# Seven-product (Winograd-Strassen) form extended from the gate/up projection to most of the SwiGLU down projection, with new DRAM staging, operand slots and pool lifetimes in the FFN

A Trainium2 kernel in Tile, reviewed for correctness before it was run.

## The reference

~~~python
import jax, jax.numpy as jnp
from jax import lax
import numpy as np
D_MODEL = 1024
BATCH = 1
SEQ = 1024
DEPTH = 2
DEC_BATCH = 8
DEC_SEQ = 1
PAST_LEN = 1024
PAGE_SIZE = 128
N_A_LAYERS = DEPTH // 2
N_B_LAYERS = DEPTH - N_A_LAYERS
CONV_WIDTH = 3
HEAD_DIM = 64
N_HEADS = D_MODEL // HEAD_DIM
N_KV_HEADS = N_HEADS // 4
GROUP = N_HEADS // N_KV_HEADS
WINDOW = 128
D_FF = -(-8 * D_MODEL // (3 * 256)) * 256
ROPE_THETA = 10000.0
EPS = 1e-6
kernel_name = "yoco_shortconv_swa_sink_decoder_step"
def rmsnorm(x, g):
    xf = x.astype(jnp.float32)
    inv = lax.rsqrt(jnp.mean(xf * xf, axis=-1, keepdims=True) + EPS)
    return (xf * inv).astype(x.dtype) * g
def rope(x, pos):
    half = HEAD_DIM // 2
    freqs = ROPE_THETA ** (-jnp.arange(half, dtype=jnp.float32) / half)
    ang = pos.astype(jnp.float32)[:, None] * freqs[None, :]
    cos = jnp.cos(ang)[:, None, :].astype(x.dtype)
    sin = jnp.sin(ang)[:, None, :].astype(x.dtype)
    x1, x2 = x[..., :half], x[..., half:]
    return jnp.concatenate([x1 * cos - x2 * sin, x2 * cos + x1 * sin], axis=-1)
def short_conv(h, prefix, w_in, conv_w, w_out):
    b, c, xv = jnp.split(h @ w_in, 3, axis=-1)
    u = c * xv
    u_ext = jnp.concatenate([prefix.astype(u.dtype), u], axis=1)
    L = h.shape[1]
    y = conv_w[0] * u_ext[:, 0:L]
    for j in range(1, CONV_WIDTH):
        y = y + conv_w[j] * u_ext[:, j:j + L]
    return (b * y) @ w_out, u_ext[:, -(CONV_WIDTH - 1):]
def swiglu(h, w_gu, w_down):
    g, u = jnp.split(h @ w_gu, 2, axis=-1)
    return (jax.nn.silu(g) * u) @ w_down
def window_attention(q, k, v, sinks, prefix_valid):
    N, Lq = q.shape[0], q.shape[1]
    Lk = k.shape[1]
    qg = q.reshape(N, Lq, N_KV_HEADS, GROUP, HEAD_DIM)
    s = jnp.einsum('nqkgd,nskd->nkgqs', qg, k).astype(jnp.float32) * (HEAD_DIM ** -0.5)
    a = jnp.arange(Lq)[:, None]
    bidx = jnp.arange(Lk)[None, :]
    band = (bidx > a) & (bidx <= a + WINDOW)
    valid = band[None] & ((bidx >= WINDOW)[None] | prefix_valid[:, None, None])
    s = jnp.where(valid[:, None, None], s, -jnp.inf)
    sink = sinks.astype(jnp.float32).reshape(1, N_KV_HEADS, GROUP, 1, 1)
    m = jnp.maximum(jnp.max(s, axis=-1, keepdims=True), sink)
    p = jnp.exp(s - m)
    denom = jnp.sum(p, axis=-1, keepdims=True) + jnp.exp(sink - m)
    o = jnp.einsum('nkgqs,nskd->nqkgd', (p / denom).astype(v.dtype), v)
    return o.reshape(N, Lq, N_HEADS * HEAD_DIM)
def trunk(x, pos, conv_prefix, k_prefix, v_prefix,
          norm_a, w_in_a, conv_w, w_out_a,
          norm_kv, w_kv,
          norm_b, w_q, w_o, sinks,
          norm_ffn, w_gu, w_down, norm_final):
    N, L = x.shape[0], x.shape[1]
    conv_states = []
    for l in range(N_A_LAYERS):
        out, st = short_conv(rmsnorm(x, norm_a[l]), conv_prefix[l], w_in_a[l], conv_w[l], w_out_a[l])
        x = x + out
        x = x + swiglu(rmsnorm(x, norm_ffn[l]), w_gu[l], w_down[l])
        conv_states.append(st)
    conv_states = jnp.stack(conv_states, axis=0)
    k, v = jnp.split(rmsnorm(x, norm_kv) @ w_kv, 2, axis=-1)
    k = rope(k.reshape(N, L, N_KV_HEADS, HEAD_DIM), pos)
    v = v.reshape(N, L, N_KV_HEADS, HEAD_DIM)
    if k_prefix is None:
        nblk = L // WINDOW
        zpad = jnp.zeros((N, WINDOW, N_KV_HEADS, HEAD_DIM), k.dtype)
        def band_keys(t):
            prev = jnp.concatenate([zpad, t[:, :-WINDOW]], axis=1).reshape(N * nblk, WINDOW, N_KV_HEADS, HEAD_DIM)
            cur = t.reshape(N * nblk, WINDOW, N_KV_HEADS, HEAD_DIM)
            return jnp.concatenate([prev, cur], axis=1)
        kb, vb = band_keys(k), band_keys(v)
        prefix_valid = jnp.tile(jnp.arange(nblk) > 0, N)
        k_win, v_win = k[:, -WINDOW:], v[:, -WINDOW:]
    else:
        kb = jnp.concatenate([k_prefix.astype(k.dtype), k], axis=1)
        vb = jnp.concatenate([v_prefix.astype(v.dtype), v], axis=1)
        prefix_valid = jnp.ones((N,), dtype=bool)
        k_win, v_win = kb[:, -WINDOW:], vb[:, -WINDOW:]
    for l in range(N_B_LAYERS):
        h = rmsnorm(x, norm_b[l])
        q = rope((h @ w_q[l]).reshape(N, L, N_HEADS, HEAD_DIM), pos)
        if k_prefix is None:
            qb = q.reshape(N * (L // WINDOW), WINDOW, N_HEADS, HEAD_DIM)
            o = window_attention(qb, kb, vb, sinks[l], prefix_valid).reshape(N, L, N_HEADS * HEAD_DIM)
        else:
            o = window_attention(q, kb, vb, sinks[l], prefix_valid)
        x = x + o @ w_o[l]
        li = N_A_LAYERS + l
        x = x + swiglu(rmsnorm(x, norm_ffn[li]), w_gu[li], w_down[li])
    return rmsnorm(x, norm_final), conv_states, k_win, v_win
def setup_inputs(seed: int = 0) -> dict:
    key = jax.random.key(seed)
    ks = jax.random.split(key, 24)
    f32 = jnp.float32
    D = D_MODEL
    def nrm(k, shape, scale):
        return jax.random.normal(k, shape, f32) * scale
    def gain(k, shape):
        return 1.0 + 0.05 * jax.random.normal(k, shape, f32)
    return {
        "x_prompt": nrm(ks[0], (BATCH, SEQ, D), 1.0),
        "x_sample": nrm(ks[1], (DEC_BATCH, DEC_SEQ, D), 1.0),
        "cache_conv": nrm(ks[2], (N_A_LAYERS, DEC_BATCH, CONV_WIDTH - 1, D), 1.0),
        "cache_k": nrm(ks[3], (DEC_BATCH, WINDOW, N_KV_HEADS, HEAD_DIM), 1.0),
        "cache_v": nrm(ks[4], (DEC_BATCH, WINDOW, N_KV_HEADS, HEAD_DIM), 1.0),
        "norm_a": gain(ks[5], (N_A_LAYERS, D)),
        "w_in_a": nrm(ks[6], (N_A_LAYERS, D, 3 * D), D ** -0.5),
        "conv_w": nrm(ks[7], (N_A_LAYERS, CONV_WIDTH, D), CONV_WIDTH ** -0.5),
        "w_out_a": nrm(ks[8], (N_A_LAYERS, D, D), D ** -0.5),
        "norm_kv": gain(ks[9], (D,)),
        "w_kv": nrm(ks[10], (D, 2 * N_KV_HEADS * HEAD_DIM), D ** -0.5),
        "norm_b": gain(ks[11], (N_B_LAYERS, D)),
        "w_q": nrm(ks[12], (N_B_LAYERS, D, N_HEADS * HEAD_DIM), D ** -0.5),
        "w_o": nrm(ks[13], (N_B_LAYERS, N_HEADS * HEAD_DIM, D), (N_HEADS * HEAD_DIM) ** -0.5),
        "sinks": nrm(ks[14], (N_B_LAYERS, N_HEADS), 0.5),
        "norm_ffn": gain(ks[15], (DEPTH, D)),
        "w_gu": nrm(ks[16], (DEPTH, D, 2 * D_FF), D ** -0.5),
        "w_down": nrm(ks[17], (DEPTH, D_FF, D), D_FF ** -0.5),
        "norm_final": gain(ks[18], (D,)),
    }
def reference(x_prompt, x_sample, cache_conv, cache_k, cache_v,
              norm_a, w_in_a, conv_w, w_out_a, norm_kv, w_kv,
              norm_b, w_q, w_o, sinks, norm_ffn, w_gu, w_down, norm_final):
    B, L = x_prompt.shape[0], x_prompt.shape[1]
    S = x_sample.shape[1]
    pos_prompt = jnp.arange(L, dtype=jnp.int32)
    pos_sample = PAST_LEN + jnp.arange(S, dtype=jnp.int32)
    conv_zero = jnp.zeros((N_A_LAYERS, B, CONV_WIDTH - 1, D_MODEL), x_prompt.dtype)
    y_prompt, conv_prompt, k_win_prompt, v_win_prompt = trunk(
        x_prompt, pos_prompt, conv_zero, None, None,
        norm_a, w_in_a, conv_w, w_out_a, norm_kv, w_kv,
        norm_b, w_q, w_o, sinks, norm_ffn, w_gu, w_down, norm_final)
    y_sample, conv_sample, k_win_sample, v_win_sample = trunk(
        x_sample, pos_sample, cache_conv, cache_k, cache_v,
        norm_a, w_in_a, conv_w, w_out_a, norm_kv, w_kv,
        norm_b, w_q, w_o, sinks, norm_ffn, w_gu, w_down, norm_final)
    return (y_prompt, y_sample, conv_prompt, k_win_prompt, v_win_prompt, conv_sample, k_win_sample, v_win_sample)
_drawn_inputs = setup_inputs
def setup_inputs(seed=0):
    import zlib
    import numpy as np
    out = dict(_drawn_inputs(seed))
    spreads = {}
    factors = {'norm_b': 8.0, 'sinks': 30.143}
    for name, (base, spread) in spreads.items():
        noise = np.random.default_rng([zlib.crc32(name.encode()), seed]).standard_normal(out[name].shape)
        drawn = base * np.exp(spread * noise) if base else spread * noise
        out[name] = __import__('jax').numpy.asarray(drawn.astype(out[name].dtype))
    for name, factor in factors.items():
        out[name] = (out[name] * factor).astype(out[name].dtype)
    return out
~~~

## The kernel before

This version passed the check below.

Parts that the change does not touch are left out, as marked.

~~~python
from contextlib import ExitStack
from functools import partial
import numpy as np
import concourse.bass as bass
import concourse.tile as tile
from concourse import mybir
from concourse._compat import with_exitstack
F32 = mybir.dt.float32
F32R = mybir.dt.float32r
I32 = mybir.dt.int32
AF = mybir.ActivationFunctionType
ALU = mybir.AluOpType
AX = mybir.AxisListType
P = 128
D = 1024
NC = D // P
SEQ = 1024
NS = 8
T = SEQ + NS
DFF = 2816
NJ = DFF // P
W = 128
NKV = 4
HD = 64
EPS = 1e-6
MAGIC = 1597463007.0
NEG = -3.0e38
TT = [(0, 384), (384, 768), (768, T)]
TH = T // 2
TS = TH // 2
FT = [(i * TS, (i + 1) * TS) for i in range(4)]
NP = NJ // 2
CONV_ROUNDS = [(0, 4), (4, 8)]
HID = [c for m in range(NP) for c in (m, m + NP)]
FFN_ROUNDS = [(0, 4), (4, 8), (8, 12), (12, 16), (16, 18), (18, 22)]
S_GAIN = 0
S_CONVW = 48
S_SINK = 72
S_SROW = 88
S_NEG = 89
S_N = 90
C_ID, C_ONE, C_MU, C_MC, C_MP = range(5)
@with_exitstack
def trunk_kernel(ctx, tc, A):
    nc = tc.nc
    V, S, G, PE, Q = nc.vector, nc.scalar, nc.gpsimd, nc.tensor, nc.sync
    const = ctx.enter_context(tc.tile_pool(name="const", bufs=1))
    nt = ctx.enter_context(tc.tile_pool(name="nt", bufs=2))
    wp = ctx.enter_context(tc.tile_pool(name="wp", bufs=3))
    dr = ctx.enter_context(tc.tile_pool(name="dr", bufs=1, space=bass.MemoryType.DRAM))
    xd = dr.tile([P, NC, T], F32, name="xd")
    hd = dr.tile([NJ, P, 2, T], F32, name="hd")
    x = const.tile([P, NC, T], F32, name="x")
    Hh = const.tile([P, NC, T], F32R, name="Hh")
    Hl = const.tile([P, NC, T], F32R, name="Hl")
    cst = const.tile([P, 5, P], F32, name="cst")
    sm = const.tile([P, S_N], F32, name="sm")
    inv = const.tile([P, T], F32, name="inv")
    inv_tok = const.tile([P, len(TT), 4], F32, name="inv_tok")
    ident = cst[:, C_ID, :]
    ones = cst[:, C_ONE, :]
    never = sm[:, None, S_NEG : S_NEG + 1]
    def bc(ap, n):
        return ap[:, None, :].broadcast_to([P, n, P])
    def gain(i, k):
        return sm[:, S_GAIN + i * NC + k : S_GAIN + i * NC + k + 1]
    def fetch(src, n):
        raw = wp.tile([P, 1024], F32, name="wraw", bufs=3)
        Q.dma_start(raw[:, :n], src)
        return raw
    def load_w(src, n, lo=V, rows=None, raw=None, parts=1):
        raw = fetch(src, n) if raw is None else raw
        wh = wp.tile([P, 1024], F32R, name="wh", bufs=4)
        wl = wp.tile([P, 1024], F32R, name="wl", bufs=4)
        if rows is not None:
            gi, k0, nk = rows
            g = sm[:, S_GAIN + gi * NC + k0 : S_GAIN + gi * NC + k0 + nk]
            r3 = raw[:, :n].rearrange("p (k c) -> p k c", k=nk)
            G.tensor_tensor(
                r3, r3, g[:, :, None].broadcast_to([P, nk, n // nk]), op=ALU.mult
            )
        for i in range(parts):
            c = slice(i * n // parts, (i + 1) * n // parts)
            S.activation(wh[:, c], raw[:, c], AF.Copy)
            lo.tensor_tensor(wl[:, c], raw[:, c], wh[:, c].bitcast(F32), op=ALU.subtract)
        return wh, wl
    pools = []
    def mm_tile():
        pool, pairs = pools[-1]
        if pairs:
            return pool.tile([P, 2, 512], F32, name="mm2")[:, 0]
        return pool.tile([P, 512], F32, name="mm")
    pending = []
    def later(groups, fn):
        if groups:
            pending.append([groups, fn])
        else:
            fn()
    def tick():
        for p in pending:
            p[0] -= 1
        while pending and pending[0][0] <= 0:
            pending.pop(0)[1]()
    def mm3(out, wh, wl, col0, xs, part=None):
        n = len(xs)
        for i in range(n) if part is None else part:
            xh, xl = xs[i]
            c = slice(col0 + i * P, col0 + (i + 1) * P)
            PE.matmul(out, wh[:, c], xh, start=i == 0, stop=False)
            PE.matmul(out, wh[:, c], xl, start=False, stop=False)
            PE.matmul(out, wl[:, c], xh, start=False, stop=i == n - 1)
        if i == n - 1:
            tick()
    def h_chunks(a, b):
        return [(Hh[:, k, a:b], Hl[:, k, a:b]) for k in range(NC)]
    def split(hi, lo, src, eng=V):
        S.activation(hi, src, AF.Copy)
        eng.tensor_tensor(lo, src, hi.bitcast(F32), op=ALU.subtract)
    def new_acc():
        return nt.tile([P, 384], F32, name="acc")
    def sq_acc(acc, k, a, b, eng=None):
        w = b - a
        xc = x[:, k, a:b]
        sq = acc if k == 0 else nt.tile([P, 384], F32, name="sq")
        if eng is None:
            S.activation(sq[:, :w], xc, AF.Square)
        else:
            eng.tensor_tensor(sq[:, :w], xc, xc, op=ALU.mult)
        if k:
            G.tensor_tensor(acc[:, :w], acc[:, :w], sq[:, :w], op=ALU.add)
    def token_blocks(w):
        nb = w // P
        at = [(t * P, t * P, P) for t in range(nb)]
        if w % P:
            at.append((w - P, nb * P, w % P))
        return at
    def rms_tokens(acc, w, y):
        at = token_blocks(w)
        n = len(at)
        ps = mm_tile()
        for t, (o, _, _) in enumerate(at):
            PE.matmul(ps[:, t : t + 1], acc[:, o : o + P], ones[:, 0:1], start=True, stop=True)
        st = nt.tile([P, 3, 4], F32, name="nst", bufs=1)
        v, z = st[:, 0, :n], st[:, 1, :n]
        y = st[:, 2, :n] if y is None else y[:, :n]
        V.tensor_scalar(v, ps[:, :n], 1.0 / D, EPS, op0=ALU.mult, op1=ALU.add)
        V.tensor_scalar(
            y.bitcast(I32), v.bitcast(I32), -0.5, MAGIC, op0=ALU.mult, op1=ALU.add
        )
        for _ in range(3):
            V.tensor_tensor(z, y, y, op=ALU.mult)
            V.scalar_tensor_tensor(z, z, -0.5, v, op0=ALU.mult, op1=ALU.mult)
            V.scalar_tensor_tensor(y, z, 1.5, y, op0=ALU.add, op1=ALU.mult)
        dg = nt.tile([P, 384], F32, name="dg", bufs=1)
        for t, (_, c, m) in enumerate(at):
# ... lines 156 to 159 left out
    def spread(dg, w):
        ib = mm_tile()
        PE.matmul(ib[:, :w], ones, dg[:, :w], start=True, stop=True)
        return ib[:, :w]
    def stats(acc, ti, first, second, then=None):
        a, b = TT[ti]
        def one():
# ... lines 167 to 173 left out
    def prep(k, a, b, gi):
# ... lines 175 to 177 left out
        else:
# ... lines 179 to 181 left out
            )
    def x_add(ps, m, a, b):
        V.tensor_tensor(x[:, m, a:b], ps, x[:, m, a:b], op=ALU.add)
    k0, k1 = slice(0, 4), slice(4, 8)
    extra = {}
    owed = []
    def extra_splits(s):
        a0, b0 = FT[s]
        a1, b1 = FT[2 + s]
        for e, src in enumerate((x[:, k1, a1:b1], x[:, k0, a1:b1], x[:, k1, a0:b0])):
            split(extra["h"][:, e, :, a0:b0], extra["l"][:, e, :, a0:b0], src)
    def ffn_operands(ti):
# ... lines 194 to 209 left out
        else:
            owed.append(s)
    def ffn_tile(acc, ti, gi, first, second):
        a, b = FT[ti]
        Q.dma_start(xd[:, :, a:b], x[:, :, a:b])
# ... lines 215 to 255 left out
    def conv_mixer():
        with tc.tile_pool(name="cv", bufs=2) as cv:
            us = cv.tile([P, NC, NS], F32, name="us", bufs=1)
            upre = cv.tile([P, 2, NS], F32, name="upre", bufs=1)
            ulast = cv.tile([P, NC, 2], F32, name="ulast", bufs=1)
            inv2 = cv.tile([P, T], F32, name="inv2", bufs=1)
            raw0 = start()
            cw = lambda i, j: sm[:, S_CONVW + i * 3 + j : S_CONVW + i * 3 + j + 1]
            cc = cv.tile([P, NC, 2, NS], F32, name="cin", bufs=1)
            Q.dma_start(cc, A["cconv"])
            def gate(cv, i, ti, pcxb, ub, hh, hl):
# ... lines 267 to 273 left out
                c = cv.tile([P, 384], F32, name="cc")
                V.tensor_tensor(c[:, :w], pc[:, :w], inv2[:, a:b], op=ALU.mult)
                V.tensor_tensor(ub[:, 2 + a : 2 + pb], px[:, :pw], c[:, :pw], op=ALU.mult)
                y = cv.tile([P, 384], F32, name="cy")
                V.tensor_scalar(y[:, :pw], ub[:, a:pb], cw(i, 0), None, op0=ALU.mult)
                for j in (1, 2):
                    V.scalar_tensor_tensor(
                        y[:, :pw], ub[:, a + j : pb + j], cw(i, j), y[:, :pw],
                        op0=ALU.mult, op1=ALU.add,
                    )
                if b > SEQ:
                    for j, to in ((0, upre[:, 0]), (1, upre[:, 1])):
                        G.tensor_scalar(
                            to, cc[:, i, j], cw(i, j), 1.0, op0=ALU.mult, op1=ALU.mult
                        )
                    G.tensor_tensor(upre[:, 0], upre[:, 0], upre[:, 1], op=ALU.add)
                    V.tensor_tensor(us[:, i], px[:, pw:w], c[:, pw:w], op=ALU.mult)
                    V.scalar_tensor_tensor(
                        y[:, pw:w], us[:, i], cw(i, 2), upre[:, 0],
                        op0=ALU.mult, op1=ALU.add,
                    )
                    G.tensor_copy(ulast[:, i], ub[:, SEQ : SEQ + 2])
                G.tensor_tensor(y[:, :w], y[:, :w], inv[:, a:b], op=ALU.mult)
                V.tensor_tensor(y[:, :w], pbb[:, :w], y[:, :w], op=ALU.mult)
                split(hh[:, a:b], hl[:, a:b], y[:, :w])
            accs = []
            hid = []
            rnd = 0
            for i in range(NC):
                wu = [
                    load_w(
                        A["w_in"][:, (i * 3 + s) * 1024 : (i * 3 + s + 1) * 1024], 1024,
                        raw=raw0[s] if i == 0 else None, parts=2 if i == 0 and s < 2 else 1,
                    )
                    for s in range(3)
                ]
                ub = cv.tile([P, 2 + SEQ], F32, name="ub")
                G.memset(ub[:, 0:2], 0.0)
                hh = cv.tile([P, T], F32R, name="chh", bufs=4)
                hl = cv.tile([P, T], F32R, name="chl", bufs=4)
                for ti, (a, b) in enumerate(TT):
                    if i == 0:
                        accs.append(new_acc())
                        for k in range(NC):
                            prep(k, a, b, 0)
# ... lines 319 to 322 left out
                    for s in range(3):
                        ps = mm_tile()
                        pcxb.append(ps)
                        mm3(ps[:, : b - a], *wu[s], 0, xs)
                    ev = partial(gate, cv, i, ti, pcxb, ub, hh, hl)
                    if i == 0:
                        stats(accs[ti], ti, 0, 2, ev)
                    else:
                        ev()
                hid.append((hh, hl))
                r0, r1 = CONV_ROUNDS[rnd]
                if i == r1 - 1:
                    after, tiles = None, TT
                    if i == NC - 1:
                        tiles = FT
                        after = lambda acc, ti: ffn_tile(acc, ti, 1, 2, 5)
                    down_round(hid, A[f"w_out{rnd}"], r1 - r0, "ffn", after, tiles)
                    hid = []
                    rnd += 1
            Q.dma_start(A["o_cp"], ulast)
            Q.dma_start(A["o_cs"], us)
    def pair_units(w_dram, own):
        def load(n):
            w = w_dram[:, n * 2048 : (n + 1) * 2048]
            r1, r2 = fetch(w[:, 0:1024], 1024), fetch(w[:, 1024:2048], 1024)
            if own(n) is None:
                r3 = wp.tile([P, 1024], F32, name="wraw", bufs=3)
                s1, s4 = r3[:, 0:512], r3[:, 512:1024]
            else:
                s1, s4 = own(n)
            a11, a21 = r1[:, 0:512], r1[:, 512:1024]
            a12, a22 = r2[:, 0:512], r2[:, 512:1024]
            tiles = []
            out = []
            def parts(src):
                if len(out) % 2 == 0:
                    tiles.append(
                        (
                            wp.tile([P, 1024], F32R, name="wh", bufs=4),
                            wp.tile([P, 1024], F32R, name="wl", bufs=4),
                        )
                    )
                c = slice(512 * (len(out) % 2), 512 * (len(out) % 2) + 512)
                wh, wl = tiles[-1][0][:, c], tiles[-1][1][:, c]
                split(wh, wl, src)
                out.append((wh, wl))
            G.tensor_tensor(s1, a21, a22, op=ALU.add)
            parts(a11)
            G.tensor_tensor(a21, a11, a21, op=ALU.subtract)
            parts(s1)
            G.tensor_tensor(a11, s1, a11, op=ALU.subtract)
            parts(a11)
            G.tensor_tensor(s4, a12, a11, op=ALU.subtract)
            parts(s4)
            parts(a21)
            parts(a12)
            parts(a22)
            return dict(zip((1, 5, 6, 3, 7, 2, 4), out))
        return load
    def gate_up(layer, ff):
        def tmp(i):
            return x[:, i // 2, (i % 2) * TH : (i % 2 + 1) * TH].rearrange(
                "p (s c) -> p s c", s=2
            )
        def col(t, i):
            return t[:, i * TH : (i + 1) * TH].rearrange("p (s c) -> p s c", s=2)
        p1, p5 = col(inv, 0), col(inv, 1)
        us = ff.tile([P, 2 * TH], F32, name="u23", bufs=1)
        u2, u3 = col(us, 0), col(us, 1)
        sg = {q: tmp(8 + i) for i, q in enumerate((11, 12, 21, 22))}
        hi = {q: tmp(2 * i) for i, q in enumerate((11, 12, 21, 22))}
        hv = {q: tmp(2 * i + 1) for i, q in enumerate((11, 12, 21, 22))}
        def own(n):
            if n < 2:
                return None
            k = 6 + n % 2
            return x[:, k, 0:512], x[:, k, TH : TH + 512]
        load = pair_units(A[f"w_gu{layer}"], own)
        eh, el = extra["h"], extra["l"]
        def operand(p, k, s):
            c0, c1 = slice(*FT[s]), slice(*FT[2 + s])
            if p in (1, 2, 3, 5):
                k += 4 * (p in (2, 3))
                c = c0 if p in (1, 2) else c1
                return Hh[:, k, c], Hl[:, k, c]
            e = (6, 7, 4).index(p)
            return eh[:, e, k, c0], el[:, e, k, c0]
        def group(ps, w, p, s, first):
            wh, wl = w[p]
            for k in range(4):
                xh, xl = operand(p, k, s)
                c = slice(k * P, (k + 1) * P)
                for i, (lhs, rhs) in enumerate(((wh, xh), (wh, xl), (wl, xh))):
                    PE.matmul(
                        ps[:, s, :TS], lhs[:, c], rhs, start=first and k == 0 and i == 0,
                        stop=k == 3 and i == 2, skip_group_check=not first,
                    )
            tick()
        def finish(m, q, s):
            S.activation(hi[q][:, s].bitcast(F32R), hv[q][:, s], AF.Copy)
            V.tensor_tensor(
                hv[q][:, s].bitcast(F32R), hv[q][:, s], hi[q][:, s], op=ALU.subtract
            )
            if s.stop == 2:
                k = (11, 12, 21, 22).index(q)
                c = slice(TH * (q % 2 == 0), TH * (q % 2 == 0) + TH)
                Q.dma_start(
                    hd[2 * m + (q > 20), :, :, c],
                    x[:, k, :].rearrange("p (h c) -> p h c", h=2),
                )
        def gate_step(p, banks, s, m):
            X, Y, Z = (b[:, s, :TS] for b in banks)
            if p == 1:
                S.activation(p1[:, s], X, AF.Copy)
            elif p == 5:
                S.activation(p5[:, s], Y, AF.Copy)
            elif p == 6:
                S.activation(u2[:, s], X, AF.Copy)
            elif p == 3:
                V.tensor_tensor(sg[12][:, s], Y, u2[:, s], op=ALU.add)
                S.activation(sg[12][:, s], sg[12][:, s], AF.Silu)
            elif p == 7:
                S.activation(u3[:, s], X, AF.Copy)
                G.tensor_tensor(sg[22][:, s], u3[:, s], p5[:, s], op=ALU.add)
                S.activation(sg[22][:, s], sg[22][:, s], AF.Silu)
            elif p == 2:
                V.tensor_tensor(sg[11][:, s], Z, p1[:, s], op=ALU.add)
                S.activation(sg[11][:, s], sg[11][:, s], AF.Silu)
            else:
                S.activation(sg[21][:, s], X, AF.Silu)
        def up_step(p, banks, s, m):
            X, Y, Z = (b[:, s, :TS] for b in banks)
            if p == 1:
                S.activation(p1[:, s], X, AF.Copy)
            elif p == 5:
                S.activation(p5[:, s], Y, AF.Copy)
            elif p == 6:
                S.activation(u2[:, s], X, AF.Copy)
            elif p == 3:
                V.tensor_tensor(hv[12][:, s], Y, u2[:, s], op=ALU.add)
                V.tensor_tensor(hv[12][:, s], hv[12][:, s], sg[12][:, s], op=ALU.mult)
                finish(m, 12, s)
            elif p == 7:
                S.activation(u3[:, s], X, AF.Copy)
                G.tensor_tensor(hv[22][:, s], u3[:, s], p5[:, s], op=ALU.add)
                G.tensor_tensor(hv[22][:, s], hv[22][:, s], sg[22][:, s], op=ALU.mult)
                finish(m, 22, s)
            elif p == 2:
                V.tensor_tensor(hv[11][:, s], Z, p1[:, s], op=ALU.add)
                V.tensor_tensor(hv[11][:, s], hv[11][:, s], sg[11][:, s], op=ALU.mult)
                finish(m, 11, s)
            else:
                V.tensor_tensor(hv[21][:, s], X, sg[21][:, s], op=ALU.mult)
                finish(m, 21, s)
        bank = {1: 0, 6: 0, 7: 0, 4: 0, 5: 1, 3: 1, 2: 2}
        for n in range(2 * NP):
            m, step = n // 2, up_step if n % 2 else gate_step
            w = load(n)
            banks = [pools[-1][0].tile([P, 2, 512], F32, name="mm2") for _ in range(3)]
            for subs in ((0,), (1,)) if n == 0 else ((0, 1),):
                for p in (1, 2, 5, 3, 6, 7, 4) if n == 0 else (1, 5, 6, 3, 7, 2, 4):
                    for s in subs:
                        group(banks[bank[p]], w, p, s, p in (1, 2, 5))
                    sl = slice(subs[0], subs[-1] + 1)
                    if n or p != 3:
                        step(p, banks, sl, m)
                    if n == 0 and p == 6:
                        step(3, banks, sl, m)
    def ffn(layer, gi, after, lead=None):
        with ExitStack() as es:
            ff = es.enter_context(tc.tile_pool(name=f"ff{layer}", bufs=1, reuse_waits="tile"))
            for n in "hl":
                extra[n] = ff.tile([P, 3, 4, TH], F32R, name=f"ex{n}")
            while owed:
                extra_splits(owed.pop(0))
            pools.append(
                (
                    es.enter_context(
                        tc.tile_pool(
                            name=f"pf{layer}", bufs=4, space=bass.MemoryType.PSUM,
                            reuse_waits="tile",
                        )
                    ),
                    True,
                )
            )
            if lead is not None:
                lead()
            gate_up(layer, ff)
            extra.clear()
            pools.pop()
        for k in range(NC):
            Q.dma_start(x[:, k], xd[:, k])
        psum = ExitStack()
        psp = psum.enter_context(
            tc.tile_pool(
                name=f"pd{layer}", bufs=8, space=bass.MemoryType.PSUM, reuse_waits="tile"
            )
        )
        pools.append((psp, False))
        with tc.tile_pool(name=f"fd{layer}", bufs=1, reuse_waits="tile") as fd:
            for r, (r0, r1) in enumerate(FFN_ROUNDS):
                last = r == len(FFN_ROUNDS) - 1
                hid = []
                for j in range(r0, r1):
                    if last:
                        h = fd.tile([P, T], F32R, name=f"hh{j - r0}")
                        l = fd.tile([P, T], F32R, name=f"hl{j - r0}")
                    else:
                        k = 4 * (r % 2) + j - r0
                        h, l = Hh[:, k], Hl[:, k]
                    Q.dma_start(h.bitcast(F32), hd[j, :, 0])
                    Q.dma_start(l.bitcast(F32), hd[j, :, 1])
                    hid.append((h, l))
                down_round(hid, A[f"w_down{layer}_{r}"], r1 - r0, gi, after if last else None)
        return psum
    def out_projection(ti):
        a, b = FT[ti]
        w = b - a
        acc = new_acc()
        xs = h_chunks(a, b)
        for m in range(NC):
            u = load_w(A["w_o"][:, m * 1024 : (m + 1) * 1024], 1024, lo=G)
            ps = mm_tile()
            for part in (range(0, 4), range(4, 8)):
                mm3(ps[:, :w], *u, 0, xs, part)
                yield
            x_add(ps[:, :w], m, a, b)
            sq_acc(acc, m, a, b)
        ffn_tile(acc, ti, 4, 2, 4)
    def attention(psum):
        qd = dr.tile([NKV, 2, 2, 32, 4, T], F32, name="qd")
        kd = dr.tile([2, 2, 32, NKV, T], F32, name="kd")
        with tc.tile_pool(name="at", bufs=1) as at:
            k2 = at.tile([P, NKV, SEQ], F32R, name="k2")
            with tc.tile_pool(name="ro", bufs=1) as ro:
                rotary_projections(ro, qd, kd, k2)
            psum.close()
            pools.pop()
            vt = {}
            with (
                tc.tile_pool(name="psa", bufs=3, space=bass.MemoryType.PSUM) as psp,
                tc.tile_pool(name="psb", bufs=1, space=bass.MemoryType.PSUM) as ps2,
                tc.tile_pool(name="bl", bufs=1) as bl,
            ):
                pools.append((psp, False))
                rest = attend(ps2, at, bl, qd, kd, k2, vt)
                pools.pop()
        return rest
    def rotary_projections(ro, qd, kd, k2):
        rope = ro.tile([P, 2, T], F32, name="rope")
        Q.dma_start(rope, A["rope"])
        def rope_pair(wa, wb, a, b, q_scale, first=False):
# ... lines 576 to 581 left out
            m = [ro.tile([P, 384], F32, name=f"rm{i}")[:, :w] for i in range(4)]
            if first:
                iv = inv[:, None, a:b].broadcast_to([P, 2, w])
                V.tensor_tensor(rope[:, :, a:b], rope[:, :, a:b], iv, op=ALU.mult)
            cos, sin = rope[:, 0, a:b], rope[:, 1, a:b]
# ... lines 587 to 589 left out
            V.tensor_tensor(m[2], pb[:, :w], cos, op=ALU.mult)
            G.tensor_tensor(m[0], m[0], m[1], op=ALU.subtract)
            G.tensor_tensor(m[2], m[2], m[3], op=ALU.add)
            st = ro.tile([P, 4, 384], F32R, name="stg", bufs=2)[:, :, :w]
            for ab in range(2):
                src = m[2 * ab]
                hi, lo = st[:, ab], st[:, 2 + ab]
                if q_scale == 1.0:
                    split(hi, lo, src)
                else:
                    S.activation(hi, src, AF.Copy, scale=q_scale)
                    V.scalar_tensor_tensor(
                        lo, src, q_scale, hi.bitcast(F32), op0=ALU.mult, op1=ALU.subtract
                    )
            return m[0], m[2], st
        wa = load_w(A["w_k"][:, 0:1024], 1024, rows=(2, 0, NC))
        wb = load_w(A["w_k"][:, 1024:2048], 1024, rows=(2, 0, NC))
        for a, b in TT:
            w = b - a
            pb = min(b, SEQ)
            ka, kb, st = rope_pair(wa, wb, a, b, 1.0, True)
            Q.dma_start(
                kd[:, :, :, :, a:b].rearrange("hl ab d g t -> (d g) (hl ab) t"),
                st.bitcast(F32),
            )
            Q.dma_start(
                k2[:, :, a:pb].bitcast(F32),
                kd[:, :, :, :, a:pb].rearrange("hl ab d g t -> (hl ab d) g t"),
            )
            if b == T:
# ... lines 620 to 624 left out
        for g in range(NKV):
# ... lines 626 to 629 left out
            for a, b in TT:
                _, _, st = rope_pair(wa, wb, a, b, HD**-0.5)
                Q.dma_start(
                    qd[g, :, :, :, :, a:b].rearrange("hl ab d h t -> (d h) (hl ab) t"),
                    st.bitcast(F32),
                )
    def attend(ps2, at, bl, qd, kd, k2, vt):
# ... lines 637 to 640 left out
        def value_rows(name, c0):
# ... lines 642 to 649 left out
            vt[name] = at.tile([P, 256], F32, name=f"vt{name}")
# ... lines 651 to 656 left out
        def softmax_rows(comb, n):
            st = bl.tile([P, 3, 4], F32, name="st", bufs=3)
# ... lines 659 to 671 left out
        def new_comb():
            return bl.tile([P, 4, W + 1], F32, name="comb", bufs=3)
        class Block:
            def __init__(self, g, i):
                self.g, self.i = g, i
            def load(self):
                self.q = []
                t0 = self.i * W
                for hl in range(2):
                    t = bl.tile([P, 4, W], F32R, name=f"q{hl}", bufs=3)
# ... lines 682 to 689 left out
            def scores(self):
                g, i = self.g, self.i
                sc = ps2.tile([P, 4, 256], F32, name="sc")
# ... lines 693 to 713 left out
            def turn(self):
                pt = ps2.tile([P, 4, W], F32, name="pt")
                for s in range(4):
                    PE.transpose(pt[:, s, :], self.comb[:, s, 0:W], ident)
                pc = bl.tile([P, 4, W], F32, name="pc", bufs=2)
                V.tensor_tensor(pc, pt, bc(cst[:, C_MC, :], 4), op=ALU.mult)
                self.pv = [(vt[self.i], pc)]
                if self.i:
                    pu = bl.tile([P, 4, W], F32, name="pu", bufs=2)
                    V.tensor_tensor(pu, pt, bc(cst[:, C_MP, :], 4), op=ALU.mult)
                    self.pv.append((vt[self.i - 1], pu))
            def values(self):
                g, t0 = self.g, self.i * W
                po = ps2.tile([P, 4, W], F32, name="po", bufs=2)
# ... lines 728 to 735 left out
        class Samples:
            def load(self):
                q0 = bl.tile([P, 2, 2, 8, NS], F32, name="qs")
                kn = bl.tile([P, 2, 2, NS], F32, name="kn")
# ... lines 740 to 756 left out
                for h in range(2):
                    t = wp.tile([P, 4, 2, W], F32, name="wraw", bufs=3)
# ... lines 759 to 764 left out
            def scores(self):
# ... lines 766 to 773 left out
                ss = nt.tile([P, P], F32, name="sq")
                S.activation(ss, sT[:, :P], AF.Copy)
                sc = ps2.tile([P, 4, 256], F32, name="sc")
# ... lines 777 to 781 left out
            def turn(self):
                pt = ps2.tile([P, 4, W], F32, name="pt")
                PE.transpose(pt[:, 0, :], self.comb[:, 0, 0:W], ident)
                self.pT = nt.tile([P, P], F32, name="sq")
                S.activation(self.pT, pt[:, 0, :], AF.Copy)
                self.vc = []
                for h in range(2):
                    t = wp.tile([P, 4, 256], F32, name="wraw", bufs=3)
# ... lines 790 to 794 left out
            def values(self):
                po = ps2.tile([P, 4, W], F32, name="po", bufs=2).rearrange("p a b -> p (a b)")
# ... lines 797 to 850 left out
    def start():
        a, b = TT[0]
        warm = nt.tile([P, 2, 4], F32, name="nst", bufs=1)
# ... lines 854 to 856 left out
        raw = [wp.tile([P, 1024], F32, name="wraw", bufs=3) for _ in range(3)]
# ... lines 858 to 866 left out
        for a, b in TT[1:]:
            Q.dma_start(x[:, :, a:b], A["xT"][:, :, a:b])
        return raw
    def final(acc, ti):
        a, b = TT[ti]
        last = b == T
        def one():
            dg = rms_tokens(acc, b - a, inv_tok[:, ti])
            if last:
                while pending:
                    pending.pop(0)[1]()
            later(0 if last else 2 + ti, partial(two, dg))
        def two(dg):
            iv = spread(dg, b - a)
            S.activation(inv[:, a:b], iv, AF.Copy)
            for n in range(4):
                later(0 if last else n + ti, partial(scale, iv, 2 * n))
        def scale(iv, k0):
            for k in (k0, k0 + 1):
                y = x[:, k, a:b]
                if k in ((1, 4, 7), (), (4, 5))[ti]:
                    G.tensor_tensor(y, y, inv[:, a:b], op=ALU.mult)
                    S.activation(y, y, AF.Copy, scale=gain(5, k))
                else:
                    V.scalar_tensor_tensor(
                        y, y, gain(5, k), iv, op0=ALU.mult, op1=ALU.mult
                    )
            Q.dma_start(A["o_y"][:, k0 : k0 + 2, a:b], x[:, k0 : k0 + 2, a:b])
        later(0 if last else 2, one)
    def finish_tile(rest):
        for _ in rest:
            pass
    with tc.tile_pool(name="ps1", bufs=8, space=bass.MemoryType.PSUM) as psp:
        pools.append((psp, False))
        conv_mixer()
        pools.pop()
    psum = ffn(0, None, lambda acc, ti: stats(acc, ti, 2, 4 if ti == 2 else 8))
    rest = attention(psum)
    psum = ffn(1, "final", final, partial(finish_tile, rest))
    psum.close()
    Q.dma_start(A["o_ks"], A["cache_k"])
    Q.dma_start(A["o_vs"], A["cache_v"])
# ... lines 909 to 913 left out
def _quarters(w, pairs):
    return [
        w[(4 * h + k) * P : (4 * h + k + 1) * P, _chunk_cols(m)]
        for pair in pairs for h in range(2) for m in pair for k in range(4)
    ]
def _pack(parts):
    return np.ascontiguousarray(np.concatenate(parts, axis=1))
def _chunk_cols(m):
    return slice(m * P, (m + 1) * P)
def _prepare(i):
    f = {k: np.asarray(v) for k, v in i.items()}
    a = {}
    xt = np.concatenate([f["x_prompt"][0], f["x_sample"][:, 0]], axis=0)
    a["xT"] = np.ascontiguousarray(xt.T.reshape(NC, P, T).transpose(1, 0, 2))
    gains = [
        f["norm_a"][0], f["norm_ffn"][0], f["norm_kv"], f["norm_b"][0], f["norm_ffn"][1],
        f["norm_final"],
    ]
    small = [g.reshape(NC, P).T for g in gains]
    small.append(f["conv_w"][0].reshape(3, NC, P).transpose(2, 1, 0).reshape(P, 24))
    a["cconv"] = np.ascontiguousarray(
        f["cache_conv"][0].reshape(NS, 2, NC, P).transpose(3, 2, 1, 0)
    )
    sk = f["sinks"][0]
    small.append(np.broadcast_to(sk, (P, 16)))
    small.append(np.tile(sk, NS).reshape(P, 1))
    small.append(np.full((P, 1), NEG, np.float32))
    a["small"] = _pack(small)
    j = np.arange(P)
    cst = np.zeros((P, 5, P), np.float32)
# ... lines 944 to 951 left out
    pos = np.concatenate([np.arange(SEQ), np.full(NS, SEQ)]).astype(np.float32)
    ang = (pos[:, None] * freqs[None, :]).astype(np.float32)
    rope = np.stack([np.cos(ang), np.sin(ang)]).astype(np.float32)
    a["rope"] = np.ascontiguousarray(np.repeat(rope.transpose(2, 0, 1), 4, axis=0))
    w = f["w_in_a"][0]
    a["w_in"] = _pack(
        _units(w, [_chunk_cols(s * NC + i) for i in range(NC) for s in (1, 2, 0)], NC)
    )
    chunks = [_chunk_cols(m) for m in range(NC)]
    for r, (r0, r1) in enumerate(CONV_ROUNDS):
        a[f"w_out{r}"] = _pack(_units(f["w_out_a"][0], chunks, r1 - r0, r0))
    for l in range(2):
        a[f"w_gu{l}"] = _pack(
            _quarters(f["w_gu"][l], [(s * NJ + m, s * NJ + m + NP) for m in range(NP) for s in range(2)])
        )
        down = f["w_down"][l].reshape(NJ, P, D)[HID].reshape(DFF, D)
        for r, (r0, r1) in enumerate(FFN_ROUNDS):
            a[f"w_down{l}_{r}"] = _pack(_units(down, chunks, r1 - r0, r0))
    wk, wv = f["w_kv"][:, : NKV * HD], f["w_kv"][:, NKV * HD :]
    kcols = np.arange(NKV * HD).reshape(NKV, 2, 32).transpose(1, 2, 0).reshape(2, P)
    a["w_k"] = _pack(_units(wk, list(kcols), NC))
    a["w_v"] = _pack(_units(wv, [slice(0, 256)], NC))
    qc = np.arange(D).reshape(NKV, 4, 2, 32).transpose(0, 2, 3, 1)
    a["w_q"] = _pack(_units(f["w_q"][0], list(qc.reshape(8, P)), NC))
    orow = np.arange(D).reshape(2, 2, 4, HD).transpose(0, 2, 1, 3).reshape(D)
    a["w_o"] = _pack(_units(f["w_o"][0][orow], chunks, NC))
    ck, cv = f["cache_k"], f["cache_v"]
    a["kcT"] = np.ascontiguousarray(
        np.roll(ck, -1, axis=1)
        .reshape(NS, W, 2, 2, HD)
        .transpose(3, 4, 0, 2, 1)
        .reshape(P, NS, 2, W)
    )
    a["vc"] = np.ascontiguousarray(
        np.roll(cv, -1, axis=1).reshape(NS, W, NKV * HD).transpose(1, 0, 2)
    )
    a["cache_k"] = np.ascontiguousarray(ck[:, 1:].reshape(NS, -1))
    a["cache_v"] = np.ascontiguousarray(cv[:, 1:].reshape(NS, -1))
    a["cache_c"] = np.ascontiguousarray(f["cache_conv"][0, :, 1])
    return a
_OUTS = {
# ... lines 993 to 1003 left out
def kernel(**inputs):
    import concourse.bacc as _bacc
    from concourse.bass_utils import run_bass_kernel_spmd as _run
    nc = _bacc.Bacc("TRN2", target_bir_lowering=False, num_devices=1)
    arrays = _prepare(inputs)
    A = {
        n: nc.dram_tensor(n, v.shape, mybir.dt.from_np(v.dtype), kind="ExternalInput").ap()
        for n, v in arrays.items()
    }
    for n, s in _OUTS.items():
        A[n] = nc.dram_tensor(n, s, F32, kind="ExternalOutput").ap()
    with tile.TileContext(nc) as tc:
        trunk_kernel(tc, A)
    r = _run(nc, [arrays], core_ids=[0]).results[0]
    y = np.asarray(r["o_y"]).transpose(2, 1, 0).reshape(T, D)
    cp = np.asarray(r["o_cp"]).transpose(2, 1, 0).reshape(1, 1, 2, D)
    cs = np.asarray(r["o_cs"]).transpose(2, 1, 0).reshape(NS, D)
    conv_s = np.stack([np.asarray(r["o_c0"]), cs], axis=1)[None]
    def heads(t):
        n = t.shape[-1]
        return np.asarray(t).reshape(32, NKV, 2, n).transpose(3, 1, 2, 0).reshape(n, NKV, HD)
    kp = heads(r["o_kp"])[None]
    vp = np.asarray(r["o_vp"]).reshape(1, W, NKV, HD)
    kn = heads(r["o_kn"])[:, None]
    vn = np.asarray(r["o_vn"]).reshape(NS, 1, NKV, HD)
    ks = np.concatenate([np.asarray(r["o_ks"]).reshape(NS, W - 1, NKV, HD), kn], axis=1)
    vs = np.concatenate([np.asarray(r["o_vs"]).reshape(NS, W - 1, NKV, HD), vn], axis=1)
    return (
        np.ascontiguousarray(y[:SEQ][None]), np.ascontiguousarray(y[SEQ:][:, None]),
# ... lines 1033 to 1035 left out
~~~

## The change

The gate/up product already runs as seven block products instead of eight. This version does the same for the down projection over 16 of the 22 hidden chunks. `gate_up` forms the seven combinations of the hidden quadrants, splits each into a high and a low fp32r part and stages them in `sd`. `down_seven` then loads them into slots, combines the four weight quadrants on the fly and folds the seven products straight into the residual `x`. The last three chunk pairs keep the ordinary path through `hd` and `down_round`.

~~~diff
--- before.py
+++ after.py
@@ -30,10 +30,12 @@
 TS = TH // 2
 FT = [(i * TS, (i + 1) * TS) for i in range(4)]
 NP = NJ // 2
 CONV_ROUNDS = [(0, 4), (4, 8)]
-HID = [c for m in range(NP) for c in (m, m + NP)]
-FFN_ROUNDS = [(0, 4), (4, 8), (8, 12), (12, 16), (16, 18), (18, 22)]
+SP = 8
+SEVEN = (1, 5, 6, 3, 7, 2, 4)
+HID = [c for m in range(SP, NP) for c in (m, m + NP)]
+FFN_ROUNDS = [(0, 2), (2, 6)]
 S_GAIN = 0
 S_CONVW = 48
 S_SINK = 72
 S_SROW = 88
@@ -48,9 +50,10 @@
     nt = ctx.enter_context(tc.tile_pool(name="nt", bufs=2))
     wp = ctx.enter_context(tc.tile_pool(name="wp", bufs=3))
     dr = ctx.enter_context(tc.tile_pool(name="dr", bufs=1, space=bass.MemoryType.DRAM))
     xd = dr.tile([P, NC, T], F32, name="xd")
-    hd = dr.tile([NJ, P, 2, T], F32, name="hd")
+    hd = dr.tile([NJ - 2 * SP, P, 2, T], F32, name="hd")
+    sd = dr.tile([SP, 7, P, T], F32, name="sd")
     x = const.tile([P, NC, T], F32, name="x")
     Hh = const.tile([P, NC, T], F32R, name="Hh")
     Hl = const.tile([P, NC, T], F32R, name="Hl")
     cst = const.tile([P, 5, P], F32, name="cst")
@@ -376,23 +379,21 @@
             parts(s4)
             parts(a21)
             parts(a12)
             parts(a22)
-            return dict(zip((1, 5, 6, 3, 7, 2, 4), out))
+            return dict(zip(SEVEN, out))
         return load
-    def gate_up(layer, ff):
-        def tmp(i):
-            return x[:, i // 2, (i % 2) * TH : (i % 2 + 1) * TH].rearrange(
-                "p (s c) -> p s c", s=2
-            )
-        def col(t, i):
-            return t[:, i * TH : (i + 1) * TH].rearrange("p (s c) -> p s c", s=2)
-        p1, p5 = col(inv, 0), col(inv, 1)
-        us = ff.tile([P, 2 * TH], F32, name="u23", bufs=1)
-        u2, u3 = col(us, 0), col(us, 1)
-        sg = {q: tmp(8 + i) for i, q in enumerate((11, 12, 21, 22))}
-        hi = {q: tmp(2 * i) for i, q in enumerate((11, 12, 21, 22))}
-        hv = {q: tmp(2 * i + 1) for i, q in enumerate((11, 12, 21, 22))}
+    def col(t, i):
+        return t[:, i * TH : (i + 1) * TH].rearrange("p (s c) -> p s c", s=2)
+    BANK = {1: 0, 6: 0, 7: 0, 4: 0, 5: 1, 3: 1, 2: 2}
+    def three_banks():
+        return [pools[-1][0].tile([P, 2, 512], F32, name="mm2") for _ in range(3)]
+    def gate_up(layer, us):
+        p1, p5, u2, u3 = col(inv, 0), col(inv, 1), col(us, 0), col(us, 1)
+        sg = {
+            q: col(x[:, 4 + i // 2], i % 2) for i, q in enumerate((11, 12, 21, 22))
+        }
+        puts = 0
         def own(n):
             if n < 2:
                 return None
             k = 6 + n % 2
@@ -417,20 +418,42 @@
                         ps[:, s, :TS], lhs[:, c], rhs, start=first and k == 0 and i == 0,
                         stop=k == 3 and i == 2, skip_group_check=not first,
                     )
             tick()
-        def finish(m, q, s):
-            S.activation(hi[q][:, s].bitcast(F32R), hv[q][:, s], AF.Copy)
-            V.tensor_tensor(
-                hv[q][:, s].bitcast(F32R), hv[q][:, s], hi[q][:, s], op=ALU.subtract
-            )
-            if s.stop == 2:
-                k = (11, 12, 21, 22).index(q)
+        def put(m, src, q=None, p=None):
+            nonlocal puts
+            k = puts % 4
+            puts += 1
+            hi, lo = col(x[:, k], 0), col(x[:, k], 1)
+            if src is None:
+                G.tensor_tensor(lo, sg[22], sg[12], op=ALU.subtract)
+                src = lo
+            S.activation(hi.bitcast(F32R), src, AF.Copy)
+            V.tensor_tensor(lo.bitcast(F32R), src, hi, op=ALU.subtract)
+            if p is not None:
+                Q.dma_start(sd[m, SEVEN.index(p)], x[:, k])
+            else:
                 c = slice(TH * (q % 2 == 0), TH * (q % 2 == 0) + TH)
                 Q.dma_start(
-                    hd[2 * m + (q > 20), :, :, c],
+                    hd[2 * (m - SP) + (q > 20), :, :, c],
                     x[:, k, :].rearrange("p (h c) -> p h c", h=2),
                 )
+        def finish(m, q):
+            if m >= SP:
+                put(m, sg[q], q=q)
+            elif q == 22:
+                put(m, None, p=7)
+                put(m, sg[22], p=3)
+            elif q == 11:
+                put(m, sg[11], p=1)
+                V.tensor_tensor(sg[12], sg[12], sg[11], op=ALU.subtract)
+                put(m, sg[12], p=5)
+                V.tensor_tensor(sg[22], sg[22], sg[12], op=ALU.subtract)
+                put(m, sg[22], p=6)
+            elif q == 21:
+                put(m, sg[21], p=2)
+                V.tensor_tensor(sg[21], sg[21], sg[22], op=ALU.subtract)
+                put(m, sg[21], p=4)
         def gate_step(p, banks, s, m):
             X, Y, Z = (b[:, s, :TS] for b in banks)
             if p == 1:
                 S.activation(p1[:, s], X, AF.Copy)
@@ -458,80 +481,142 @@
                 S.activation(p5[:, s], Y, AF.Copy)
             elif p == 6:
                 S.activation(u2[:, s], X, AF.Copy)
             elif p == 3:
-                V.tensor_tensor(hv[12][:, s], Y, u2[:, s], op=ALU.add)
-                V.tensor_tensor(hv[12][:, s], hv[12][:, s], sg[12][:, s], op=ALU.mult)
-                finish(m, 12, s)
+                V.tensor_tensor(u2[:, s], Y, u2[:, s], op=ALU.add)
+                V.tensor_tensor(sg[12][:, s], u2[:, s], sg[12][:, s], op=ALU.mult)
+                finish(m, 12)
             elif p == 7:
                 S.activation(u3[:, s], X, AF.Copy)
-                G.tensor_tensor(hv[22][:, s], u3[:, s], p5[:, s], op=ALU.add)
-                G.tensor_tensor(hv[22][:, s], hv[22][:, s], sg[22][:, s], op=ALU.mult)
-                finish(m, 22, s)
+                G.tensor_tensor(u3[:, s], u3[:, s], p5[:, s], op=ALU.add)
+                G.tensor_tensor(sg[22][:, s], u3[:, s], sg[22][:, s], op=ALU.mult)
+                finish(m, 22)
             elif p == 2:
-                V.tensor_tensor(hv[11][:, s], Z, p1[:, s], op=ALU.add)
-                V.tensor_tensor(hv[11][:, s], hv[11][:, s], sg[11][:, s], op=ALU.mult)
-                finish(m, 11, s)
+                V.tensor_tensor(p1[:, s], Z, p1[:, s], op=ALU.add)
+                V.tensor_tensor(sg[11][:, s], p1[:, s], sg[11][:, s], op=ALU.mult)
+                finish(m, 11)
             else:
-                V.tensor_tensor(hv[21][:, s], X, sg[21][:, s], op=ALU.mult)
-                finish(m, 21, s)
-        bank = {1: 0, 6: 0, 7: 0, 4: 0, 5: 1, 3: 1, 2: 2}
+                V.tensor_tensor(sg[21][:, s], X, sg[21][:, s], op=ALU.mult)
+                finish(m, 21)
         for n in range(2 * NP):
             m, step = n // 2, up_step if n % 2 else gate_step
             w = load(n)
-            banks = [pools[-1][0].tile([P, 2, 512], F32, name="mm2") for _ in range(3)]
+            banks = three_banks()
             for subs in ((0,), (1,)) if n == 0 else ((0, 1),):
-                for p in (1, 2, 5, 3, 6, 7, 4) if n == 0 else (1, 5, 6, 3, 7, 2, 4):
+                for p in (1, 2, 5, 3, 6, 7, 4) if n == 0 else SEVEN:
                     for s in subs:
-                        group(banks[bank[p]], w, p, s, p in (1, 2, 5))
+                        group(banks[BANK[p]], w, p, s, p in (1, 2, 5))
                     sl = slice(subs[0], subs[-1] + 1)
                     if n or p != 3:
                         step(p, banks, sl, m)
                     if n == 0 and p == 6:
                         step(3, banks, sl, m)
+    def down_weights(w):
+        raw = fetch(w, 1024)
+        a21, a11, a12, a22 = (raw[:, i * 256 : (i + 1) * 256] for i in range(4))
+        comb = wp.tile([P, 1024], F32, name="wraw", bufs=3)
+        s1, s2, s3, s4 = (comb[:, i * 256 : (i + 1) * 256] for i in range(4))
+        G.tensor_tensor(s1, a21, a22, op=ALU.add)
+        G.tensor_tensor(s2, s1, a11, op=ALU.subtract)
+        G.tensor_tensor(s4, a12, s2, op=ALU.subtract)
+        G.tensor_tensor(s3, a11, a21, op=ALU.subtract)
+        out = {}
+        for src, ps in ((raw[:, 256:1024], (1, 2, 4)), (comb, (5, 6, 7, 3))):
+            wh = wp.tile([P, 1024], F32R, name="wh", bufs=4)
+            wl = wp.tile([P, 1024], F32R, name="wl", bufs=4)
+            n = 256 * len(ps)
+            split(wh[:, :n], wl[:, :n], src)
+            for i, p in enumerate(ps):
+                c = slice(i * 256, (i + 1) * 256)
+                out[p] = wh[:, c], wl[:, c]
+        return out
+    def down_seven(layer, r, slots, us):
+        for e in range(7):
+            for j in range(2):
+                Q.dma_start(slots[2 * e + j].bitcast(F32), sd[2 * r + j, e])
+        p1, u2, u3 = col(inv, 0), col(inv, 1), col(us, 0)
+        for m in range(4):
+            n = (4 * r + m) * 1024
+            w = down_weights(A[f"w_down{layer}_s"][:, n : n + 1024])
+            banks = three_banks()
+            X, Y, Z = (b[:, :, :TS] for b in banks)
+            x11, x12 = col(x[:, m], 0), col(x[:, m], 1)
+            x21, x22 = col(x[:, m + 4], 0), col(x[:, m + 4], 1)
+            for e, p in enumerate(SEVEN):
+                wh, wl = w[p]
+                first = p in (1, 2, 5)
+                for s in range(2):
+                    for j in range(2):
+                        c = slice(j * P, (j + 1) * P)
+                        o = slots[2 * e + j]
+                        xh = o[:, s * TS : (s + 1) * TS]
+                        xl = o[:, TH + s * TS : TH + (s + 1) * TS]
+                        for i, (lhs, rhs) in enumerate(((wh, xh), (wh, xl), (wl, xh))):
+                            PE.matmul(
+                                banks[BANK[p]][:, s, :TS], lhs[:, c], rhs,
+                                start=first and j == 0 and i == 0, stop=j == 1 and i == 2,
+                                skip_group_check=not first,
+                            )
+                if p == 1:
+                    S.activation(p1, X, AF.Copy)
+                    V.tensor_tensor(x11, x11, p1, op=ALU.add)
+                elif p == 5:
+                    V.tensor_tensor(x22, Y, x22, op=ALU.add)
+                elif p == 6:
+                    S.activation(u2, X, AF.Copy)
+                    G.tensor_tensor(x12, x12, u2, op=ALU.add)
+                elif p == 3:
+                    V.tensor_tensor(x12, Y, x12, op=ALU.add)
+                elif p == 7:
+                    S.activation(u3, X, AF.Copy)
+                    G.tensor_tensor(x22, x22, u3, op=ALU.add)
+                elif p == 2:
+                    V.tensor_tensor(x11, Z, x11, op=ALU.add)
+                else:
+                    V.tensor_tensor(x21, X, x21, op=ALU.add)
     def ffn(layer, gi, after, lead=None):
         with ExitStack() as es:
-            ff = es.enter_context(tc.tile_pool(name=f"ff{layer}", bufs=1, reuse_waits="tile"))
-            for n in "hl":
-                extra[n] = ff.tile([P, 3, 4, TH], F32R, name=f"ex{n}")
-            while owed:
-                extra_splits(owed.pop(0))
-            pools.append(
-                (
-                    es.enter_context(
-                        tc.tile_pool(
-                            name=f"pf{layer}", bufs=4, space=bass.MemoryType.PSUM,
-                            reuse_waits="tile",
-                        )
-                    ),
-                    True,
+            us = es.enter_context(tc.tile_pool(name=f"us{layer}", bufs=1)).tile(
+                [P, 2 * TH], F32, name="u23"
+            )
+            with tc.tile_pool(
+                name=f"pf{layer}", bufs=4, space=bass.MemoryType.PSUM, reuse_waits="tile"
+            ) as psp:
+                pools.append((psp, True))
+                with tc.tile_pool(name=f"ff{layer}", bufs=1, reuse_waits="tile") as ff:
+                    for n in "hl":
+                        extra[n] = ff.tile([P, 3, 4, TH], F32R, name=f"ex{n}")
+                    while owed:
+                        extra_splits(owed.pop(0))
+                    if lead is not None:
+                        lead()
+                    gate_up(layer, us)
+                    extra.clear()
+                fd = es.enter_context(
+                    tc.tile_pool(name=f"fd{layer}", bufs=1, reuse_waits="tile")
+                )
+                def place(i):
+                    return fd.tile([P, T], F32R, name=f"s{i}")
+                own = [t[:, k] for k in range(NC) for t in (Hh, Hl)]
+                for k in (0, 4, 1, 5, 2, 6, 3, 7):
+                    Q.dma_start(x[:, k], xd[:, k])
+                for r in range(SP // 2):
+                    slots = [place(i) for i in range(12)] + own[14:] if r % 2 else own[:14]
+                    down_seven(layer, r, slots, us)
+                pools.pop()
+            psum = ExitStack()
+            psp = psum.enter_context(
+                tc.tile_pool(
+                    name=f"pd{layer}", bufs=8, space=bass.MemoryType.PSUM, reuse_waits="tile"
                 )
             )
-            if lead is not None:
-                lead()
-            gate_up(layer, ff)
-            extra.clear()
-            pools.pop()
-        for k in range(NC):
-            Q.dma_start(x[:, k], xd[:, k])
-        psum = ExitStack()
-        psp = psum.enter_context(
-            tc.tile_pool(
-                name=f"pd{layer}", bufs=8, space=bass.MemoryType.PSUM, reuse_waits="tile"
-            )
-        )
-        pools.append((psp, False))
-        with tc.tile_pool(name=f"fd{layer}", bufs=1, reuse_waits="tile") as fd:
+            pools.append((psp, False))
             for r, (r0, r1) in enumerate(FFN_ROUNDS):
                 last = r == len(FFN_ROUNDS) - 1
                 hid = []
                 for j in range(r0, r1):
-                    if last:
-                        h = fd.tile([P, T], F32R, name=f"hh{j - r0}")
-                        l = fd.tile([P, T], F32R, name=f"hl{j - r0}")
-                    else:
-                        k = 4 * (r % 2) + j - r0
-                        h, l = Hh[:, k], Hl[:, k]
+                    i = 2 * (j - r0)
+                    h, l = (place(i), place(i + 1)) if last else own[i : i + 2]
                     Q.dma_start(h.bitcast(F32), hd[j, :, 0])
                     Q.dma_start(l.bitcast(F32), hd[j, :, 1])
                     hid.append((h, l))
                 down_round(hid, A[f"w_down{layer}_{r}"], r1 - r0, gi, after if last else None)
@@ -963,9 +1048,17 @@
     for l in range(2):
         a[f"w_gu{l}"] = _pack(
             _quarters(f["w_gu"][l], [(s * NJ + m, s * NJ + m + NP) for m in range(NP) for s in range(2)])
         )
-        down = f["w_down"][l].reshape(NJ, P, D)[HID].reshape(DFF, D)
+        down = f["w_down"][l].reshape(NJ, P, D)
+        a[f"w_down{l}_s"] = _pack(
+            [
+                down[2 * r + j + kh * NP][:, _chunk_cols(m + 4 * mi)]
+                for r in range(SP // 2) for m in range(4)
+                for mi, kh in ((1, 0), (0, 0), (0, 1), (1, 1)) for j in range(2)
+            ]
+        )
+        down = down[HID].reshape(len(HID) * P, D)
         for r, (r0, r1) in enumerate(FFN_ROUNDS):
             a[f"w_down{l}_{r}"] = _pack(_units(down, chunks, r1 - r0, r0))
     wk, wv = f["w_kv"][:, : NKV * HD], f["w_kv"][:, NKV * HD :]
     kcols = np.arange(NKV * HD).reshape(NKV, 2, 32).transpose(1, 2, 0).reshape(2, P)
~~~

## The check

The check is the build for the chip, then a run in the instruction-level simulator with its race detector on. The run must end, and the outputs must be finite and agree with the reference within bounds. The ways it can end:

A. it passes
B. a data race: two accesses to the same memory (SBUF, PSUM or DRAM) that nothing orders, a PSUM bank conflict among them
C. a semaphore race: a wait that different increments can meet, or an increment or clear that is not ordered with a wait and can change what the wait sees
D. deadlock or hang: instructions wait on each other for ever, whether the build finds the cycle, the simulator stops, or the run times out
E. NaN or inf turns up in an output or on the way
F. wrong values: finite, but they differ from the reference by more than the check allows
G. a read of memory that was never written or still holds another tile's data, or an access out of bounds
H. the build refuses the kernel: no space, an operand or instruction that the hardware rules do not allow, or a check of the builder such as low-precision accumulation
I. the chip stops the program with an error

## The review, before the run

**Algebra, the first risk.**
- Weights: `down_weights` forms S1=A21+A22, S2=S1−A11, S4=A12−S2 and S3=A11−A21.
- Weight order: `_prepare` packs (mi,kh) as (1,0),(0,0),(0,1),(1,1), which is the unpacking order `a21, a11, a12, a22`. `raw[:, 256:1024]` is therefore A11, A12, A22 for products 1, 2, 4. `comb` is S1, S2, S3, S4 for products 5, 6, 7, 3.
- Hidden side: `finish` runs in the order 12, 22, 11, 21, because up_step follows `SEVEN`.
  - At q=22 it stores B22−B12 (p7) and B22 (p3).
  - At q=11 it stores B11 and T1=B12−B11, then T2=B22−T1.
  - At q=21 it stores B21 and B21−T2.
  - Each in-place change follows the last use of the old value.
- Outputs: x11 gets P1+P2. x12 gets (P1+P6)+(P5+P3). x22 gets P5+(P1+P6+P7). x21 gets P1+P6+P7+P4. The sign of P4 matches B21−T2, so all four are correct.

**Indices.**
- `sd[m, SEVEN.index(p)]` is written for 8 m × 7 products and read as `sd[2 * r + j, e]` for r 0..3, j 0..1. All 56 planes match.
- The weight offset `(4 * r + m) * 1024` covers 16 blocks, the number packed.
- HID is 8,19,9,20,10,21. `hd[2 * (m - SP) + (q > 20)]` gives the same order, and rounds (0,2),(2,6) cover its 6 planes. Two- and four-chunk rounds both existed before.
- Odd n always uses `subs` (0,1), so `put` sees both halves of each quadrant.

**PSUM.**
- `three_banks` takes 3 of 4 double-bank slots, and each `s` owns one 2 KiB bank.
- Only p 1, 5, 2 carry `start`. Products 6, 7, 4 add to X and 3 adds to Y over the same columns, so the written bits are set. This follows the start/accumulate rule on the Trainium skill's PSUM page.
- X is copied out after p1, p6 and p7, before the next accumulating product. Tile orders PE behind those reads. `gate_up` already used this pattern.
- GpSimd only touches `u2`, `u3` and `x`, all in SBUF. Each VectorE add has one PSUM input.
- The next pass's X takes the fourth slot, and Y waits on tiles that all finish earlier. There is no slot cycle.

**Slots and reuse.**
- Even r uses `own[:14]`. Odd r uses 12 `place` tiles plus `own[14:]`, which is 2 entries. Both give 14 = 7×2.
- Each `place(i)` is a new tile of a one-buffer tag, first written after the older tile's matmuls in code order.
- `raw` and `comb` use two of three `wraw` slots. Each pass uses two of four `wh`/`wl` slots. Only the 768 written columns of the first pair are read.
- The four staging rows `x[:, 0..3]` rotate, with Tile ordering each rewrite behind its DMA. `sg` sits in rows 4–5 and weight scratch in rows 6–7, so they are disjoint.
- `x` is reloaded from `xd` after every scratch use. `inv` was already scratch here and is rebuilt by the later statistics.

**Space and pool order.**
- Old peak: two `ex` tiles (49,536 B) plus `u23` (4,128 B) = 53,664 B per partition.
- New peak: `u23` plus either the `ex` tiles or 12×4,128 = 49,536 B, so the same figure.
- My count of the rest is about 159,000 B, which puts the total a few hundred bytes under 208 KiB. It is tight but unchanged.
- `pf` closes while the later `fd` is open. `attention` already closes `psum` while `at` is open, so the two spaces are independent.

**Numerics.** Three-pass fp32r splits are kept. Combination growth is a small factor, like that already accepted in gate/up.

**Least trusted place.** The pool rearrangement in `ffn`: `us` uses default reuse, and `fd` lies exactly over `ff` with almost no SBUF left. The omitted body of `down_round` comes second.

Chances: A 82%, B 3%, C 1%, D 4%, E 1%, F 4%, G 2%, H 3%, I 0%.

Forecast: A

## The result

The version passed the check. It also gave the right result on a Trainium2 chip.

## Why

The check passed and the chip gave the right result. What follows explains this from the code. No earlier try and no run with a part left out is shown, so every counterfactual below is not run.

**Algebra.** Call the weight quadrants A and the hidden quadrants B.
- `down_weights` unpacks `a21, a11, a12, a22`, which matches the packing order `((1, 0), (0, 0), (0, 1), (1, 1))`.
- Products 1, 2, 4 use A11, A12, A22. Products 5, 6, 7, 3 use S1, S2, S3, S4.
- Product 4 uses B21−T2, from `V.tensor_tensor(sg[21], sg[21], sg[22], op=ALU.subtract)`. So x21 is P1+P6+P7+P4, with a plus.
- Swapping two entries of the packing tuple would still build and give finite, wrong values.

**In-place hidden combinations.** `SEVEN` makes `up_step` finish quadrants in the order 12, 22, 11, 21. The difference for product 7, `G.tensor_tensor(lo, sg[22], sg[12], op=ALU.subtract)`, is therefore formed before `V.tensor_tensor(sg[12], sg[12], sg[11], op=ALU.subtract)` overwrites `sg[12]`. If quadrant 11 finished before 22, product 7 would silently use T1 in place of B12.

**PSUM sums.** X collects products 1, 6, 7, 4. Y collects 5 and 3. Z holds 2.
- Only 1, 5 and 2 start a group, through `first = p in (1, 2, 5)`. A start on product 6 would throw away P1.
- A tile `[P, 2, 512]` gives each `s` its own 2 KiB bank, so the start for s=1 cannot clear the bits of s=0.
- `S.activation(u2, X, AF.Copy)` stands between products 6 and 7 in code order. Tile makes product 7's write wait for that read. Placed after product 7, `u2` would hold P7 as well.

**DRAM staging.** `put` writes `sd[m, SEVEN.index(p)]` from the Q queue, and `down_seven` reads `sd[2 * r + j, e]` on the same queue. The queue alone would not order them. `sd` is a tile of pool `dr`, so Tile tracks the dependency and adds the wait. The indices cover 8×7 planes on both sides. Each plane holds the high part in columns 0 to TH and the low part after it, as `xh` and `xl` slice it.

**Scratch in `x`.** Staging uses rows 0–3, `sg` rows 4–5, and weight scratch rows 6–7. The residual returns by `Q.dma_start(x[:, k], xd[:, k])`, which Tile holds behind the staging DMAs and the last reads of `sg`. Without the reload the products would be added onto scratch.

**Space.** The tiles visible outside the FFN pools come to about 158,950 B per partition. Against about 212,800 B usable, some 53,850 B remain. `u23` plus either the two `ex` tiles or 12 slots takes 4,128 + 49,536 = 53,664 B. Thirteen private slots with `u23` would need 57,792 B and, by this count, not fit. That is why odd rounds use `[place(i) for i in range(12)] + own[14:]`. It also requires `ff` to close before `fd` opens, which the nested `with` ensures.

**Pools.** `u23` is opened before `ff` and `fd`, so it lives through both stages, and SBUF pools close last-opened first. `pf` closes before `pd` opens, so the two sets of eight banks never coexist.

**Not settled.** The error margin is not printed, so how much accuracy the extra combinations cost is unknown. The body of `down_round` is left out, so its side rests on the pass alone. The exact free space is a count, not tool output.

## On a chip

A simulator pass cannot by itself show that waits placed by Tile hold under real DMA completion times; the Trainium skill's page on DMA bandwidth and descriptors says two DMAs on one queue are not ordered for write-then-read, which is the pattern of `sd`. Here a Trainium2 run also gave the right result, but nothing shown says how often it was repeated.

## The review in hindsight

The forecast of A was right. The deciding steps were the product-by-product algebra, "Each in-place change follows the last use of the old value", and the count of the new SBUF peak against the old one. Together they argued against two possible failures, wrong values and a build refused for lack of space.

There are two small inaccuracies. The first is "GpSimd only touches `u2`, `u3` and `x`, all in SBUF". GpSimd also forms the weight sums in `comb` from `raw`, and in `put` and `up_step` it works on `lo`, `p5`, `u3` and `sg`. All of these are in SBUF, so the conclusion stands. The second is "Each VectorE add has one PSUM input": the add of `p1` into `x11` reads SBUF alone, so the limit of one PSUM input still holds.

The pool rearrangement named as least trusted turned out sound. The review noted that the peak is unchanged but did not say why the slot split is exactly 12 plus 2: by the count above, a thirteenth private slot would not fit.

## What to carry to other kernels

When a kernel moves to a seven-product form, write out each operand, its sign and its place in the packing order, then check that every in-place combination comes after the last use of the old value. Where several products share an accumulator, check that only the first starts the group and that each intermediate read stands between the right two products; the Trainium skill's PSUM page says a wrong start flag gives wrong numbers and no error. When pools are rearranged, recount the peak bytes for each stage with the new lifetimes.
